# A change to a kernel

A Trainium2 kernel in raw Bass. Each change is traced through the code before it is run; then its result is given, and at the end why.

## The inputs

From the reference program:

~~~python
D_MODEL = 1024
BATCH = 1
SEQ = 256
DEPTH = 2
GRID_W = 64
NA_HEADS = 8
NA_HEAD_DIM = 64
NA_WIN_R = 8
NA_WIN_C = 16
NA_W = NA_HEADS * NA_HEAD_DIM
MLA_HEADS = 4
MLA_Q_RANK = 384
MLA_KV_RANK = 256
MLA_NOPE = 128
MLA_ROPE = 64
MLA_V = 128
MLA_QK = MLA_NOPE + MLA_ROPE
MLA_W = MLA_HEADS * MLA_V
GQA_HEADS = 8
GQA_KV_HEADS = 2
GQA_HEAD_DIM = 64
GQA_WINDOW = 128
GQA_Q_W = GQA_HEADS * GQA_HEAD_DIM
GQA_KV_W = GQA_KV_HEADS * GQA_HEAD_DIM
BLOCK = 128
N_BRANCH = 3
D_FF = 2816
CONV_W = 3
ROPE_THETA = 10000.0
EPS = 1e-6
NEG_INF = -1e30
IN_SPLITS = (3 * NA_W, MLA_Q_RANK, MLA_KV_RANK, MLA_ROPE, GQA_Q_W, 2 * GQA_KV_W, N_BRANCH * D_MODEL)
IN_W = 3 * NA_W + MLA_Q_RANK + MLA_KV_RANK + MLA_ROPE + GQA_Q_W + 2 * GQA_KV_W + N_BRANCH * D_MODEL
DEEPNORM_ALPHA = (2 * DEPTH) ** 0.25
DEEPNORM_BETA = (8 * DEPTH) ** -0.25
LN_EPS = 1e-5
ROPE_THETA_2 = 500000.0
ROPE_FRACTION = 4
RWKV_HEAD_DIM = 64
RWKV_DIM = D_MODEL // 2
RWKV_HEADS = RWKV_DIM // RWKV_HEAD_DIM
def setup_inputs(seed=0):
    out = dict(first_inputs(seed))
    for name, value in second_inputs(seed + 1).items():
        if name != "x":
            out[name + "_2"] = value
    return out
def setup_inputs(seed=0):
    import zlib
    import numpy as np
    out = dict(_drawn_inputs(seed))
    spreads = {}
    factors = {'b_gate': 8.0,
     'na_rpb': 3.345,
     'mla_qa_g': 8.0,
     'mla_kva_g': 6.646,
     'gqa_sink': 8.0,
     'ab_w_up_2': 8.0,
     'ab_a0_2': 8.0,
     'ab_k_k_2': 59.435,
     'ab_k_a_2': 23.604,
     'ab_lnx_g_2': 28.43,
     'ab_lnx_b_2': 26.437}
    for name, (base, spread) in spreads.items():
        noise = np.random.default_rng([zlib.crc32(name.encode()), seed]).standard_normal(out[name].shape)
        drawn = base * np.exp(spread * noise) if base else spread * noise
        out[name] = __import__('jax').numpy.asarray(drawn.astype(out[name].dtype))
    for name, factor in factors.items():
        out[name] = (out[name] * factor).astype(out[name].dtype)
    return out
~~~

## The kernel

This version passes the check below. Parts that the changes do not touch are left out, as marked.

~~~python
from contextlib import ExitStack
import numpy as np
import concourse.bass as bass
from concourse import mybir
F32 = mybir.dt.float32
F32R = mybir.dt.float32r
ALU = mybir.AluOpType
ACT = mybir.ActivationFunctionType
AX = mybir.AxisListType
P = 128
T = 256
D = 1024
DFF = 2816
BIG = 1e30
KAPPA = float(np.exp(np.float32(-0.5)))
ALPHA = float(4.0 ** 0.25)
UNIT = 2048
NRAW, NHI, NLO, AHEAD_HI, AHEAD_LO = 3, 4, 3, 3, 2
NSCR = 4
HALF = 512
def shape_constants():
    i = np.arange(P)
    tok = np.arange(T)
    c = {}
    c["ident"] = np.eye(P)
    c["ones"] = np.ones((P, P))
    c["half"] = (i[:, None] // 64 == i[None, :] // 64) * 1.0
    def rope(dim, rot, theta, width):
        half = rot // 2
        f = i % width
        if dim == rot:
            inv = 1.0 / (np.float32(theta) ** (np.arange(0, dim, 2, dtype=np.float32) / np.float32(dim)))
        else:
            inv = np.float32(theta) ** (-np.arange(half, dtype=np.float32) / np.float32(half))
        ang = tok.astype(np.float32)[None, :] * inv.astype(np.float32)[f % half][:, None]
        cs = np.where((f < rot)[:, None], np.cos(ang), 1.0)
        sn = np.where((f < rot)[:, None], np.sin(ang), 0.0)
        perm = np.zeros((P, P))
        for m in range(P):
            if f[m] < half:
                perm[m + half, m] = -1.0
            elif f[m] < rot:
                perm[m - half, m] = 1.0
        return cs, sn, perm
    c["cos1"], c["sin1"], c["perm1"] = rope(64, 64, 10000.0, 64)
    c["cos2"], c["sin2"], c["perm2"] = rope(128, 32, 500000.0, 32)
    def both(ok):
        m = np.where(ok, 0.0, BIG)
        return np.concatenate([m[0:P], m[P:T]], axis=1)
    q, k = tok[:, None], tok[None, :]
    c["gmask"] = both(np.abs(q - k) <= 128)
    c["causal"] = both(k <= q)
    c["dil0"] = both((k <= q) & (q - k <= 128))
    c["dil1"] = both((k <= q) & ((q - k) % 4 == 0))
    c["dil2"] = both((k <= q) & ((q - k) % 16 == 0))
    a = i % 64
    j = np.arange(64)
    for n in range(6):
        m = 1 << n
        t, s = a[:, None], j[None, :]
        c[f"lev{n}"] = ((t // (2 * m) == s // (2 * m)) & (t % (2 * m) >= m) & (s % (2 * m) < m)) * 1.0
    c["strict"] = (j[None, :] > a[:, None]) * 1.0
    c["incl"] = (j[None, :] >= a[:, None]) * 1.0
    c["id64"] = (j[None, :] == a[:, None]) * 1.0
    c["eps"] = np.tile(np.array([[1e-6, 1e-5, 64e-5, 0.0]]), (P, 1))
    return c
CONST1 = ["ident", "ones", "half", "eps"]
CONST_A = ["cos1", "sin1", "perm1", "gmask"]
CONST_M = ["cos2", "sin2", "perm2", "causal"]
CONST_W = ["lev0", "lev1", "lev2", "lev3", "lev4", "lev5", "strict", "incl", "id64"]
CONST_D = ["cos2", "sin2", "perm2", "dil0", "dil1", "dil2"]
def pack(names, c):
    at, cols, n = {}, [], 0
    for name in names:
        at[name] = (n, c[name].shape[1])
        cols.append(c[name])
        n += c[name].shape[1]
    return at, np.ascontiguousarray(np.concatenate(cols, axis=1).astype(np.float32))
def param_list():
    out = []
# ... lines 81 to 96 left out
    at, n = {}, 0
    for key, name, _ in param_list():
        w = -(-PARAM_LEN[name] // P)
        at[key] = n
# ... lines 101 to 104 left out
class Signals:
    def __init__(self, nc, stack, tag, table):
        self.nc, self.stack, self.tag, self.table = nc, stack, tag, table
# ... lines 108 to 112 left out
    def up(self, name, *what, by=1):
        self.count[name] = self.count.get(name, 0) + by
        assert what not in self.named, what
        self.named[what] = (name, self.count[name])
        return self.sem(name)
    def same(self, what, as_):
        self.named[what] = self.named[as_]
    def at(self, *what):
        if self.table is None:
            return None, 0
        name, n = self.table[what]
        return self.sem(name), n
# ... lines 125 to 131 left out
    def wait_ge(self, sem, n):
        if n > 0 and n > self.done.get(sem.name, 0):
            self.done[sem.name] = n
            self.e.wait_ge(sem, n)
class Banks:
    def __init__(self, tiles, sig):
        self.tiles, self.sig = tiles, sig
        self.rings, self.at, self.of, self.back = {}, {}, {}, [0] * 8
        self.taken, self.takes = [0] * 8, 0
    def assign(self, **rings):
        self.rings, self.at = {k: sorted(r, key=lambda b: self.taken[b]) for k, r in rings.items()}, {k: 0 for k in rings}
    def take(self, w, key, ring="lin", readers=1):
        r = self.rings[ring]
        b = r[self.at[ring] % len(r)]
        self.at[ring] += 1
        self.takes += 1
        self.taken[b] = self.takes
        self.of[key] = b
        w.wait_ge(self.sig.sem(f"free{b}"), self.back[b])
        self.back[b] += readers
        self.sig.named[("free", key)] = (f"free{b}", self.back[b])
        return self.tiles[b]
    def full(self, key):
        return self.sig.up(f"full{self.of[key]}", "full", key)
    def tile(self, key):
        return self.tiles[self.of[key]]
    def free(self, key):
        return self.sig.sem(f"free{self.of[key]}")
class Job:
    def __init__(self, key, name, layer, rows, tiles, x, per_unit=None, kpart=None, xk=None, together=False, readers=1):
        self.key, self.name, self.layer, self.rows, self.tiles, self.x = key, name, layer, list(rows), tiles, x
# ... lines 163 to 166 left out
        self.together, self.readers = together, readers
class Split:
    def __init__(self, hi, lo, key, by_tokens=False):
        self.hi, self.lo, self.key, self.by_tokens = hi, lo, key, by_tokens
# ... lines 171 to 175 left out
def program(nc, dram, places, before):
# ... lines 177 to 179 left out
    up, at = sig.up, sig.at
# ... lines 181 to 188 left out
    banks = Banks([top.enter_context(nc.psum_tensor(f"{tag}_ps{b}", [P, 512], F32)) for b in range(8)], sig)
    raw = ring(top, "wraw", NRAW, [P, UNIT])
# ... lines 191 to 210 left out
    def par_col(key, j=0):
# ... lines 212 to 217 left out
    def weights_sp(e, w):
        off = 0
        for u in range(len(units)):
# ... lines 221 to 226 left out
            e.dma_start(raw[u % NRAW][:, 0:n], src).then_inc(up(f"w{u % NRAW}", "raw", u, by=16), 16)
            off += P * n
    def split_hi(e, w, u):
        n = unit_cols(u)
        w.wait_ge(*at("raw", u))
        if u >= NHI:
            w.wait_ge(*at("unit", u - NHI))
        e.activation(whi[u % NHI][:, 0:n], raw[u % NRAW][:, 0:n], ACT.Copy).then_inc(up("w_hi", "whi", u))
    def split_lo(e, w, u):
# ... lines 236 to 240 left out
        e.tensor_tensor(wlo[u % NLO][:, 0:n], raw[u % NRAW][:, 0:n], hi.bitcast(F32), ALU.subtract).then_inc(up("w_lo", "wlo", u))
# ... lines 242 to 252 left out
        units.append((job.name, job.layer, tuple(rows), tuple(int(c) for c in cols)))
# ... lines 254 to 258 left out
        if job.key not in unit_of:
# ... lines 260 to 271 left out
    def three(e, w, job, out, u, q, k, c0, n, last, sem=None):
# ... lines 273 to 281 left out
    def tile_pe(e, w, job, j):
        if job.together and j == 1:
            return
        here = begin(job, j)
        if job.together and j == 0:
            (u, ks, _, ng), = here
            outs = [banks.take(w, (job.key, i), readers=job.readers)[:, 0:T] for i in range(ng)]
# ... lines 289 to 297 left out
        out = banks.take(w, (job.key, j), readers=job.readers)[:, 0:T]
# ... lines 299 to 308 left out
    def wide_pe(e, w, job, j):
        bank = banks.take(w, (job.key, j))
# ... lines 311 to 329 left out
    def row_pe(e, w, job, j, pi, tb, q0=0, q1=None, ring="lin"):
        u, ks, _, _ = begin(job, j)[pi]
        x, key, n = job.x, (job.key, j, tb), len(job.tiles[j])
        q1 = len(ks) if q1 is None else q1
        if pi == 0 and q0 == 0:
            banks.take(w, key, ring)
# ... lines 336 to 364 left out
    def back_pe(e, w, rows_job, rows, job, j):
        bank = banks.take(w, (job.key, j))
# ... lines 367 to 384 left out
    def stat_pe(e, w, src, k, n, values):
        if k == 0:
            s = w.next("sums")
            if s:
                w.wait_ge(*at("stat_read", s - 1))
        i = w.next("sq")
        w.wait_ge(*at("sq", i))
        out = banks.tiles[STAT]
        kinds = [(0, src), (2, sqs[i % 2])] if values else [(2, sqs[i % 2])]
        first = k == 0
        for c, x in kinds:
            for tb in range(2):
                ins = e.matmul(out[:, c + tb:c + tb + 1], x[:, tb * P:tb * P + P], ones[:, 0:1], start=first, stop=k == n - 1 and c + tb == 3)
                first = False
        ins.then_inc(up("stat", "stat", i))
        if k == n - 1:
            sig.same(("stats", w.count["sums"] - 1), ("stat", i))
    def spread_pe(e, w, c, key, need):
        bank = banks.take(w, key)
# ... lines 404 to 407 left out
    def root_act(e, w, n):
        i = w.next("norm")
        w.wait_ge(*at("stats", i))
        e.activation(nst[:, 0:2], banks.tiles[STAT][:, 2:4], ACT.Sqrt, bias=eps_rms, scale=1.0 / (n * P)).then_inc(up("root", "root", i))
        sig.same(("stat_read", i), ("root", i))
    def root_dve(e, w):
        i = w.next("norm")
        w.wait_ge(*at("root", i))
        e.reciprocal(nst[:, 2:4], nst[:, 0:2]).then_inc(up("rinv", "rinv", i))
# ... lines 417 to 419 left out
    def rms_dve(e, w, src, n, gkey, lo, hi, key, keep=None):
# ... lines 421 to 441 left out
    def rms_act(e, w, n, hi, key, keep=None):
# ... lines 443 to 446 left out
    def rms_pool(e, w, n, lo, hi, key, keep=None):
# ... lines 448 to 453 left out
    def res_dve(e, w, job, j, tb, scale, need=None):
# ... lines 455 to 458 left out
        if scale == 1.0:
            e.tensor_tensor(x, x, out, ALU.add).then_inc(banks.free((job.key, j, tb)))
        else:
            e.scalar_tensor_tensor(x, x, scale, out, ALU.mult, ALU.add).then_inc(banks.free((job.key, j, tb)))
    def rms_sum_act(e, w, key, j, tb, need):
# ... lines 464 to 470 left out
        if j == 0:
            e.activation(s[:, 2:3], s[:, 0:1], ACT.Identity, bias=eps_rms, scale=1.0 / D).then_inc(up("sums", key, "sum0", tb))
        else:
            w.wait_ge(*at(key, "sum0", tb))
            e.activation(s[:, 3:4], s[:, 1:2], ACT.Sqrt, bias=s[:, 2:3], scale=1.0 / D).then_inc(up("x_root", key, "root", tb))
# ... lines 476 to 499 left out
    def ln_scale_act(e, w, key, tb):
        s = tst[:, tb, :]
        w.wait_ge(*at(key, "offset", tb))
        e.activation(x_half(1, tb), x_half(1, tb), ACT.Identity, bias=s[:, 5:6], scale=s[:, 4:5]).then_inc(up("x_n_act", key, "xn", 1, tb))
    def turn_x_pe(e, w, key, kind, tb):
        for q in range(4):
            bank = banks.take(w, ("xt", key, tb, q))
# ... lines 507 to 545 left out
    def gains_act(e, w, n):
# ... lines 547 to 549 left out
        e.dma_start(gains[:, 0:k, :], dram["gains"][:, n, 0:k, :]).then_inc(up("ld_g", "gains", n, by=16), 16)
# ... lines 551 to 585 left out
        for n, (j, tb) in enumerate(row_done(job)):
            ahead_to(e, w, split_hi, begun[(job.key, 0)][-1] + AHEAD_HI if n < 2 and len(begun[(job.key, 0)]) > 1 else last + AHEAD_HI if n == 3 else last - 1 + AHEAD_HI)
            if n == (2 if len(begun[(job.key, 0)]) > 1 else 0):
                e.activation(nst[:, 12:13], eps_rms, ACT.Sqrt)
            if kind == "rms":
                rms_sum_act(e, w, key, j, tb, ("free", (job.key, j, tb)))
            elif j == 1:
                ln_root_act(e, w, key, tb)
                if kind == "ln":
                    ln_scale_act(e, w, key, tb)
            if j == 1 and kind != "last":
                h_act(e, w, key, tb)
    def end_dve(e, w, job, key, kind, gkey, bkey, scale, need=None):
        last = last_unit(job)
        for n, (j, tb) in enumerate(row_done(job)):
            ahead_to(e, w, split_lo, begun[(job.key, 0)][-1] + AHEAD_LO if n < 2 and len(begun[(job.key, 0)]) > 1 else last + AHEAD_LO if n == 3 else last - 1 + AHEAD_LO)
            res_dve(e, w, job, j, tb, scale, need)
            if kind != "rms":
                ln_stats_dve(e, w, key, j, tb, ("free", (job.key, j, tb)))
            if j == 1:
                if kind == "rms":
                    rms_diag_dve(e, w, key, tb)
                elif kind == "ln":
                    ln_scale_dve(e, w, key, tb)
                if kind == "last":
                    result_dve(e, w, key, 4, tb)
                else:
                    h_dve(e, w, key, gkey, bkey, tb)
    class Turning:
        def __init__(self, key, ctx, cos, sin, perm, table):
            self.key, self.cos, self.sin, self.perm, self.table = key, cos, sin, perm, table
            self.raw, self.tmp = ring(ctx, "zrot", 2, [P, T]), ring(ctx, "trot", 2, [P, T])
    def rot_pe(e, w, job, j, tn):
        tile_pe(e, w, job, j)
        if job.together and j < 2:
            return
        if j:
            turn_pe(e, w, job, j - 1, tn)
    def turn_pe(e, w, job, j, tn):
        if job.together and j == 1:
            turn_pe(e, w, job, -1, tn)
        j = 0 if j == -1 else j
        n = w.next(tn.key)
        bank = banks.take(w, ("perm", job.key, j))
        w.wait_ge(*at("free", (job.key, j)))
        w.wait_ge(*at(*tn.table))
        e.matmul(bank[:, 0:T], tn.perm, tn.raw[n % 2][:, :], start=True, stop=True).then_inc(banks.full(("perm", job.key, j)))
    def rot_act(e, w, job, j, tn):
        ahead_act(e, w, job, j)
        n = w.next(tn.key)
        if n >= 2:
            w.wait_ge(*at("turned", tn.key, n - 2))
        w.wait_ge(*at("full", (job.key, j)))
        e.activation(tn.raw[n % 2][:, :], banks.tile((job.key, j))[:, 0:T], ACT.Copy).then_inc(banks.free((job.key, j)))
    def rot_dve(e, w, job, j, tn, place):
        ahead_dve(e, w, job, j)
        if job.together and j < 2:
            return
        if j:
            turn_dve(e, w, job, j - 1, tn, place)
    def turn_dve(e, w, job, j, tn, place):
        if job.together and j == 1:
            turn_dve(e, w, job, -1, tn, place)
        j = 0 if j == -1 else j
        n = w.next(tn.key)
        z, tmp = tn.raw[n % 2][:, :], tn.tmp[n % 2][:, :]
        dst, scale = place(j)
        w.wait_ge(*at("full", ("perm", job.key, j)))
        e.scalar_tensor_tensor(tmp, banks.tile(("perm", job.key, j))[:, 0:T], scale, tn.sin, ALU.mult, ALU.mult).then_inc(banks.free(("perm", job.key, j)))
        e.scalar_tensor_tensor(z, z, scale, tn.cos, ALU.mult, ALU.mult).then_inc(up("rot_cos", "cos", tn.key, n))
        w.wait_ge(*at("free", ("perm", job.key, j)))
        w.wait_ge(*at("cos", tn.key, n))
        e.tensor_tensor(dst, z, tmp, ALU.add).then_inc(up("rot", "turned", tn.key, n))
        sig.same(("rotated", job.key, j), ("turned", tn.key, n))
    class Gathering:
        def __init__(self, key, ctx, cos, sin, perm, table, tmp, jobs):
            self.key, self.cos, self.sin, self.perm, self.table, self.tmp, self.jobs = key, cos, sin, perm, table, tmp, jobs
            self.four = ring(ctx, "four", 2, [P, T])
        def group(self, job, q):
            n = sum(len(x.tiles) // 4 for x in self.jobs[:self.jobs.index(job)]) + q
            return n, self.four[n % 2], self.tmp[n % 2][:, :]
    def gather_pe(e, w, job, j, tn):
        tile_pe(e, w, job, j)
        if j and j % 4 == 0:
            four_pe(e, w, job, j // 4 - 1, tn)
    def four_pe(e, w, job, q, tn):
        n, four, _ = tn.group(job, q)
        bank = banks.take(w, ("perm", job.key, q))
        w.wait_ge(*at("free", (job.key, 4 * q + 3)))
        w.wait_ge(*at(*tn.table))
        e.matmul(bank[:, 0:T], tn.perm, four[:, :], start=True, stop=True).then_inc(banks.full(("perm", job.key, q)))
    def gather_act(e, w, job, j, tn, place):
        ahead_act(e, w, job, j)
        n, four, _ = tn.group(job, j // 4)
        dst, scale = place(j)
        r = slice(32 * (j % 4), 32 * (j % 4) + 32)
        ps = banks.tile((job.key, j))
        w.wait_ge(*at("full", (job.key, j)))
        e.activation(dst, ps[:, 0:T], ACT.Copy, scale=scale)
        if n >= 2:
            w.wait_ge(*at("turned", tn.key, n - 2))
        e.activation(four[r, :], ps[0:32, 0:T], ACT.Copy, scale=scale).then_inc(banks.free((job.key, j)))
    def gather_dve(e, w, job, j, tn, place):
        ahead_dve(e, w, job, j)
        if j and j % 4 == 0:
            four_dve(e, w, job, j // 4 - 1, tn, place)
    def four_dve(e, w, job, q, tn, place):
        n, four, tmp = tn.group(job, q)
        w.wait_ge(*at("full", ("perm", job.key, q)))
        e.tensor_tensor(tmp, banks.tile(("perm", job.key, q))[:, 0:T], tn.sin, ALU.mult).then_inc(banks.free(("perm", job.key, q)))
        e.tensor_tensor(four[:, :], four[:, :], tn.cos, ALU.mult).then_inc(up("rot_cos", "cos", tn.key, n))
        w.wait_ge(*at("free", ("perm", job.key, q)))
        w.wait_ge(*at("cos", tn.key, n))
        for g in range(4):
            r = slice(32 * g, 32 * g + 32)
            ins = e.tensor_tensor(place(4 * q + g)[0][0:32, :], four[r, :], tmp[r, :], ALU.add)
        ins.then_inc(up("rot", "turned", tn.key, n))
        for g in range(4):
            sig.same(("rotated", job.key, 4 * q + g), ("turned", tn.key, n))
    class Attn:
        def __init__(self, key, heads, s_ring, t_ring, small, pairs=None):
# ... lines 707 to 712 left out
    def scores_pe(e, w, a, i):
        h = a.heads[i]
        for g in range(a.ng):
            bank = banks.take(w, (a.key, "s", i, g), "att")
# ... lines 717 to 726 left out
        for what in h["tables"]:
# ... lines 728 to 784 left out
    def scores_act(e, w, a, i):
# ... lines 786 to 788 left out
        for g in range(a.ng):
# ... lines 790 to 794 left out
            for qb in range(2):
                src = S if h["masks"] is not None else banks.tile((k, "s", i, g))
                acc = st[:, c, 2 + qb:3 + qb] if a.ng == 1 else st[:, c, 6 + 2 * g + qb:7 + 2 * g + qb]
                ins = e.activation(S[:, o:o + ww[qb]], src[:, o:o + ww[qb]], ACT.Exp, bias=st[:, c, qb:qb + 1], scale=1.0 if h["plus"] else -1.0, accum_out=acc)
# ... lines 799 to 804 left out
        if h["sink"] is not None:
            for qb in range(2):
                ins = e.activation(st[:, c, 6 + qb:7 + qb], h["sink"], ACT.Exp, bias=st[:, c, qb:qb + 1], scale=-1.0)
# ... lines 808 to 815 left out
    def headturn_pe(e, w, a, i):
        h, S = a.heads[i], a.buf(i, 0)
        bank = banks.take(w, (a.key, "t", i), "att")
# ... lines 819 to 831 left out
    def values_pe(e, w, a, i):
        h, TT = a.heads[i], a.t_ring[i % len(a.t_ring)]
        bank = banks.take(w, (a.key, "v", i), "att")
        w.wait_ge(*at("free", (a.key, "t", i)))
        for what in h["vneeds"]:
# ... lines 837 to 853 left out
    def pair_scores_pe(e, w, a, n):
        bb = [banks.take(w, (a.key, "s", i, 0), "att") for i in two(n)]
# ... lines 856 to 861 left out
    def pair_values_pe(e, w, a, n):
        hh = [a.heads[i] for i in two(n)]
        bank = banks.take(w, (a.key, "v", n), "att")
# ... lines 865 to 933 left out
    class Mixer:
        def __init__(self, l):
            self.l = l
            H = Split(Hh, Hl, f"n1{l}", True)
            with ExitStack() as s1:
# ... lines 939 to 951 left out
                self.tn = Turning(f"mix{l}", s1, CA("cos1"), CA("sin1"), CA("perm1"), ("cA", l))
                with ExitStack() as s2:
                    self.bias = sb(s2, "bias", [P, 8, 2, T])
                    self.Q, self.K, self.V = sb(s2, "naQ", [P, 4, T]), sb(s2, "naK", [P, 4, T]), sb(s2, "naV", [P, 2, 512])
                    self.cq, self.ck = sb(s2, "cq", [P, 3, T]), sb(s2, "ck", [P, 2, T])
# ... lines 957 to 961 left out
            self.q = Job(f"na_q{l}", "w_in", l, range(8), pieces(0, 512), H, together=True)
# ... lines 963 to 969 left out
            self.rot = Job(f"rot{l}", "w_in", l, range(8), tiles + pieces(2752, 2880), H)
# ... lines 971 to 973 left out
            self.uqr = Job(f"uqr{l}", "mla_w_uq", l, range(3), tiles, self.cqs, per_unit=2)
# ... lines 975 to 1010 left out
            for h in range(4):
                heads.append(head(widths=[T, T], d=P,
                                  needs=[("free", (self.uq.key, h)), ("free", (self.uk.key, h)), ("rotated", self.uqr.key, h // 2), ("rotated", self.rot.key, 0)],
# ... lines 1014 to 1016 left out
            for c in range(4):
                pairs.append(halves(self.gq[:, c, :], self.gk))
                for g in range(2):
                    h = c + 4 * g
                    heads.append(head(masks=[[gm[:, 0:T], gm[:, T:2 * T]]], widths=[T, T], d=64, sink=self.nsink[:, h:h + 1],
                                      needs=[("rotated", self.rot.key, 1 + c), ("rotated", self.rot.key, 5)], tables=[("cA", l), ("nsink", l)],
                                      v=lambda kb, g=g: self.gv[:, kb, 64 * g:64 * g + 64], vneeds=[("free", ("gvt", l))], out=(self.ys[2], c, 1)))
            self.mg_heads = Attn(f"mg{l}", heads, S_ring, T_ring, small, pairs)
            fill = [("lat", j) for j in range(5)] + [("latk",)] + [("rot", j) for j in range(6)] + [("vg",), ("vg_turn",)]
            self.first, fill = pair_steps(4, fill, 1, 2)
            self.first += fill
            gates_brs = lambda br: [(w, br, j + d) for j in range(0, 8, 2) for w in ("gate", "br") for d in range(2)]
            self.second, fill = pair_steps(6, gates_brs(0) + gates_brs(1), 2, 3)
            self.rest = fill + gates_brs(2)
        def place(self, j):
            if j == 0:
                return self.kp[:, :], 1.0
            if j < 5:
                return self.gq[:, j - 1, :], -0.125
            return self.gk[:, :], 1.0
        def place_uq(self, j):
            return self.qp[:, j, :], -(192.0 ** -0.5)
        def pe(self, e, w):
            banks.assign(lin=ALL, att=ALL)
            first_rows_pe(e, w, self.v, f"n1{self.l}", "rms")
            for j in range(4):
                tile_pe(e, w, self.q, j)
            for j in range(4):
                tile_pe(e, w, self.k, j)
            banks.assign(lin=SOME, att=ATT)
            for what, *i in self.first:
                if what in ("scores", "turns", "weights", "values"):
                    pair_pe(e, w, self.na, what, *i)
# ... lines 1050 to 1070 stand in the diff
                else:
                    bank = banks.take(w, ("gvt", self.l))
                    w.wait_ge(*at("free", (self.vg.key, 0)))
                    for tb in range(2):
                        ins = e.transpose(bank[:, tb * P:tb * P + P], self.gvt[:, tb * P:tb * P + P], ident)
                    ins.then_inc(banks.full(("gvt", self.l)))
            banks.assign(lin=ALL, att=ALL)
            for j in range(2):
                rot_pe(e, w, self.uqr, j, self.tn)
            turn_pe(e, w, self.uqr, 1, self.tn)
            for j in range(4):
                tile_pe(e, w, self.uq, j)
            for j in range(4):
                tile_pe(e, w, self.uk, j)
            for b in row_blocks(self.uv):
                row_pe(e, w, self.uv, *b)
            banks.assign(lin=SOME, att=ATT)
            for what, *i in self.second:
                if what in ("scores", "turns", "weights", "values"):
                    pair_pe(e, w, self.mg_heads, what, *i)
                elif what == "gate":
                    tile_pe(e, w, self.gates[i[0]], i[1])
                else:
                    tile_pe(e, w, self.brs[i[0]], i[1])
            banks.assign(lin=ALL, att=ALL)
            for what, br, j in self.rest:
                tile_pe(e, w, self.gates[br] if what == "gate" else self.brs[br], j)
            end_pe(e, w, self.out, f"n2{self.l}", "rms")
        def act(self, e, w):
            l = self.l
            first_rows_act(e, w, self.v, self.V)
            for j in range(4):
                ahead_act(e, w, self.q, j)
                w.wait_ge(*at("full", (self.q.key, j)))
                e.mul(self.Q[:, j, :], banks.tile((self.q.key, j))[:, 0:T], 0.125).then_inc(banks.free((self.q.key, j)))
            for j in range(4):
                ahead_act(e, w, self.k, j)
            for what, *i in self.first:
                if what in ("scores", "turns", "weights", "values"):
                    pair_act(e, w, self.na, what, *i)
                elif what == "lat":
                    j, = i
                    ahead_act(e, w, self.lat, j)
                    dst = self.cq[:, j, :] if j < 3 else self.ck[:, j - 3, :]
                    w.wait_ge(*at("full", (self.lat.key, j)))
# ... lines 1116 to 1131 stand in the diff
                    e.activation(self.gvt[:, :], banks.tile((self.vg.key, 0))[:, 0:T], ACT.Copy).then_inc(banks.free((self.vg.key, 0)))
                else:
                    w.wait_ge(*at("full", ("gvt", l)))
                    e.activation(self.gv[:, :, :], banks.tile(("gvt", l))[:, 0:T].rearrange("p (a c) -> p a c", a=2), ACT.Copy).then_inc(banks.free(("gvt", l)))
            for j in range(2):
                rot_act(e, w, self.uqr, j, self.tn)
            for j in range(4):
                ahead_act(e, w, self.uq, j)
                w.wait_ge(*at("full", (self.uq.key, j)))
                e.mul(self.qn[:, j, :], banks.tile((self.uq.key, j))[:, 0:T], -(192.0 ** -0.5)).then_inc(banks.free((self.uq.key, j)))
            for j in range(4):
                ahead_act(e, w, self.uk, j)
            ahead_act(e, w, self.uv, 0)
            for tb in range(2):
                row_act(e, w, self.uv, 0, tb, self.vm[:, tb, :])
            for what, *i in self.second:
                if what in ("scores", "turns", "weights", "values"):
                    pair_act(e, w, self.mg_heads, what, *i)
                else:
                    self.branch_act(e, w, what, *i)
            for what, *i in self.rest:
                self.branch_act(e, w, what, *i)
            end_act(e, w, self.out, f"n2{l}", "rms")
        def bias_sp(self, e, w, rq):
            l = self.l
            w.wait_ge(*at("full", ("xt", f"n1{l}", 1, 3)))
            src = dram["rpb"][l, :, :, 3 - rq:7 - rq, :].rearrange("p h r c -> p h (r c)")
            r2, qb = rq % 2, rq // 2
            e.dma_start(self.bias[64 * r2:64 * r2 + 64, :, qb, :], src).then_inc(up(f"ld_b{rq}", "rpb", l, rq, by=16), 16)
        def tables_sp(self, e, w):
            w.wait_ge(*at("full", ("xt", f"n1{self.l}", 1, 3)))
            e.dma_start(self.cA[:, :], dram["cA"]).then_inc(up("ld_A", "cA", self.l, by=16), 16)
        def loads_sp(self):
            return [lambda e, w, rq=rq: self.bias_sp(e, w, rq) for rq in range(4)] + [self.tables_sp]
        def branch_act(self, e, w, what, br, j):
            job = self.gates[br] if what == "gate" else self.brs[br]
            ahead_act(e, w, job, j)
            if what == "gate":
                i = 8 * br + j
                if i >= NSCR:
                    w.wait_ge(*at("gate_free", self.l, i - NSCR))
                w.wait_ge(*at("full", (job.key, j)))
                e.activation(scr[i % NSCR][:, :], banks.tile((job.key, j))[:, 0:T], ACT.Sigmoid, bias=par_col(f"b_gate{self.l}", i)).then_inc(banks.free((job.key, j)))
            elif br == 2:
                w.wait_ge(*at("gate_free", self.l, 16 + j))
                e.activation(self.y0[:, j, :], self.mg[:, j, :], ACT.Copy).then_inc(up("m_hi", self.merged.key, "hi", j))
        def dve(self, e, w):
            l = self.l
            ahead_dve(e, w, self.v, 0)
            for j in range(4):
                ahead_dve(e, w, self.q, j)
            for j in range(4):
                ahead_dve(e, w, self.k, j)
                w.wait_ge(*at("full", (self.k.key, j)))
                e.tensor_copy(self.K[:, j, :], banks.tile((self.k.key, j))[:, 0:T]).then_inc(banks.free((self.k.key, j)))
            for what, *i in self.first:
                if what in ("scores", "turns", "weights", "values"):
                    pair_dve(e, w, self.na, what, *i)
# ... lines 1190 to 1205 stand in the diff
            for j in range(2):
                rot_dve(e, w, self.uqr, j, self.tn, self.place_uq)
            turn_dve(e, w, self.uqr, 1, self.tn, self.place_uq)
            for j in range(4):
                ahead_dve(e, w, self.uq, j)
            for j in range(4):
                ahead_dve(e, w, self.uk, j)
                w.wait_ge(*at("full", (self.uk.key, j)))
                e.tensor_copy(self.kn[:, j, :], banks.tile((self.uk.key, j))[:, 0:T]).then_inc(banks.free((self.uk.key, j)))
            ahead_dve(e, w, self.uv, 0)
            for what, *i in self.second:
                if what in ("scores", "turns", "weights", "values"):
                    pair_dve(e, w, self.mg_heads, what, *i)
                elif what in ("gate", "br"):
                    self.branch_dve(e, w, what, *i)
            for what, *i in self.rest:
                self.branch_dve(e, w, what, *i)
            end_dve(e, w, self.out, f"n2{l}", "rms", f"norm2_g{l}", None, 1.0)
        def branch_dve(self, e, w, what, br, j):
            job = self.gates[br] if what == "gate" else self.brs[br]
            ahead_dve(e, w, job, j)
            if what == "gate":
                return
            i = 8 * br + j
            g, m, out = scr[i % NSCR][:, :], self.mg[:, j, :], banks.tile((job.key, j))[:, 0:T]
            w.wait_ge(*at("free", (self.gates[br].key, j)))
            w.wait_ge(*at("full", (job.key, j)))
            if br == 0:
                e.tensor_tensor(m, g, out, ALU.mult).then_inc(banks.free((job.key, j)))
                sig.same(("gate_free", self.l, i), ("free", (job.key, j)))
                return
            e.tensor_tensor(g, g, out, ALU.mult).then_inc(banks.free((job.key, j)))
            if br == 2:
                w.wait_ge(*at(self.merged.key, "hi", j))
                e.tensor_tensor(self.y1[:, j, :], m, self.y0[:, j, :].bitcast(F32), ALU.subtract).then_inc(up("m_lo", self.merged.key, "lo", j))
        def pool(self, e, w):
            l = self.l
            w.wait_ge(*at("full", ("xt", f"n1{l}", 1, 3)))
            o_s = atP[0][f"sink{l}"]
            e.tensor_scalar(self.nsink[:, :], par[:, o_s:o_s + 8], -1.0, None, ALU.mult).then_inc(up("zeros", "nsink", l))
            rms_pool(e, w, 3, self.cqs.lo, self.cqs.hi, self.cqs.key)
            rms_pool(e, w, 2, self.cks.lo, self.cks.hi, self.cks.key)
            for what, br, j in [s for s in self.second + self.rest if s[0] == "br"]:
                if br:
                    i = 8 * br + j
                    w.wait_ge(*at("free", (self.brs[br].key, j)))
                    w.wait_ge(*at("gate_free", l, i - 8))
                    e.tensor_tensor(self.mg[:, j, :], self.mg[:, j, :], scr[i % NSCR][:, :], ALU.add).then_inc(up("merge", "gate_free", l, i))
    class Ffn:
        def __init__(self, l):
            self.l = l
            with ExitStack() as s1:
                fh, fl = sb(s1, "fh", [P, 22, T], F32R), sb(s1, "fl", [P, 22, T], F32R)
                self.ab = ring(s1, "ab", 4, [P, 2, T])
                self.rows = sb(s1, "rows", [P, 2, HALF])
            self.f = Split(fh, fl, f"f{l}")
            tiles = []
            for m in range(22):
                tiles += [np.arange(P * m, P * m + P), np.arange(DFF + P * m, DFF + P * m + P)]
            self.up_ = Job(f"up{l}", "w_up", l, range(8), tiles, Split(Hh, Hl, f"n2{l}", True))
            self.first = Job(f"first{l}", "w_up", l, range(8), [np.concatenate(tiles[0:4])], Split(Hh, Hl, f"n2{l}", True), per_unit=1, kpart=4)
            self.order = [2, 0, 1] + list(range(3, 22))
            self.down = Job(f"down{l}", "w_down", l, range(22), HALVES, self.f, per_unit=1, kpart=4)
            self.next = f"n1{l + 1}" if l == 0 else "nf", f"norm1_g{l + 1}" if l == 0 else "final_g"
        def pe(self, e, w):
            banks.assign(lin=EVERY, att=EVERY)
            first_rows_pe(e, w, self.first, f"n2{self.l}", "rms")
            for m in self.order:
                for g in range(2):
                    if m < 2:
                        back_pe(e, w, self.first, self.rows, self.up_, 2 * m + g)
                    else:
                        tile_pe(e, w, self.up_, 2 * m + g)
            end_pe(e, w, self.down, self.next[0], "rms")
        def act(self, e, w):
            l, k = self.l, self.f.key
            first_rows_act(e, w, self.first, self.rows)
            for p in range(23):
                if p < 22:
                    m = self.order[p]
                    for g in range(2):
# ... lines 1287 to 1291 left out
                        e.activation(self.ab[p % 4][:, g, :], banks.tile((self.up_.key, j))[:, 0:T], ACT.Identity,
                                     bias=par_col(f"conv_b{l}", f), scale=par_col(f"conv1_{l}", f)).then_inc(up("conv", "conv", l, j))
# ... lines 1294 to 1387 left out
    class Rwkv:
        def __init__(self, key):
            H = Split(Hh, Hl, key, True)
# ... lines 1391 to 1402 left out
                    T_ring = [spare[:, 0:384], sb(s2, "T", [P, 384])]
# ... lines 1404 to 1422 left out
            self.z = Job("z", "ab_w_in_2", 0, range(8), [zcols[j] for j in self.order], H, together=True)
# ... lines 1424 to 1507 left out
        def prep_pe(self, e, w, s):
# ... lines 1509 to 1511 left out
            if 1 <= s <= 4:
                for c in ((0, 1), (2, 3))[(s - 1) % 2]:
                    cc = slice(P * c, P * c + P)
                    if s < 3:
                        bank = banks.take(w, ("lw", c))
# ... lines 1517 to 1519 left out
                    else:
                        bank = banks.take(w, ("la", c))
                        w.wait_ge(*at("z", 12))
                        e.matmul(bank[:, 0:T], lora[64:128, 0, cc], Z[64:128, 12, 1:T + 1], start=True, stop=True).then_inc(banks.full(("la", c)))
            elif s == 5:
                bank = banks.take(w, ("kk2",))
# ... lines 1526 to 1530 left out
            elif s == 7:
                for tb in range(2):
                    bank = banks.take(w, ("kkr", tb))
# ... lines 1534 to 1538 left out
            elif s in (12, 13):
                for c in ((0, 1), (2, 3))[s - 12]:
                    cc = slice(P * c, P * c + P)
                    bank = banks.take(w, ("lg", c))
# ... lines 1543 to 1545 left out
            elif s in (14, 15):
                c2 = s - 14
                bank = banks.take(w, ("bon", c2))
# ... lines 1549 to 1555 left out
        def turn_tokens_pe(self, e, w, key, src):
            for tb in range(2):
                bank = banks.take(w, ("tok", key, tb))
# ... lines 1559 to 1561 left out
        def prep_act(self, e, w, s):
# ... lines 1563 to 1583 left out
            elif s == 6:
                w.wait_ge(*at("cs"))
                e.activation(ex, cs, ACT.Exp, scale=-KAPPA).then_inc(up("decay", "ex"))
                w.wait_ge(*at("cs_before"))
                e.activation(sg, sg, ACT.Exp, scale=-KAPPA).then_inc(up("decay", "ex_before"))
            elif s == 7:
                w.wait_ge(*at("end"))
                w.wait_ge(*at("FC1"))
                e.activation(self.FC[:, :, 0:3], self.end[:, :, 0:3], ACT.Exp, scale=-KAPPA).then_inc(up("decay", "FC"))
                e.activation(cs, cs, ACT.Exp, scale=KAPPA).then_inc(up("decay", "ex_inv"))
# ... lines 1594 to 1708 left out
        def rows_of(self, c2, par, turned):
            r = 64 * (c2 ^ par if turned else c2)
            return slice(r, r + 64)
        QUADS = [(0, 0), (1, 1), (0, 1), (1, 0)]
        def quads_pe(self, e, w, key, tbk, lhs, rhs, from_turned, to_turned, *needs):
            bb = [banks.take(w, (key, tbk, par)) for par in range(2)]
# ... lines 1715 to 1733 left out
        def ends_pe(self, e, w, c):
            bank = banks.take(w, ("bk", c))
# ... lines 1736 to 1745 left out
        def query_pe(self, e, w, tbk):
            BH, KH, AR = self.BH, self.KH, self.AR
            bb = [banks.take(w, ("tr", tbk, par)) for par in range(2)]
# ... lines 1749 to 1766 left out
        def source_pe(self, e, w, c):
            tbk, c2 = c // 2, c % 2
            r = slice(64 * c2, 64 * c2 + 64)
            bank = banks.take(w, ("g", c))
# ... lines 1771 to 1780 left out
        def norm_pe(self, e, w, tb, s):
            tt = slice(P * tb, P * tb + P)
            yv, sv, g8 = self.KH[:, :, tt], self.sq[:, :, tt], self.gst[:, tb, :]
            if s == 0:
                bank = banks.take(w, ("ymean", tb))
                w.wait_ge(*at("free", ("by", 2 * tb + 1)))
                w.wait_ge(*at("free", ("by", 2 * tb)))
                e.matmul(bank[:, :], half, yv, start=True, stop=True).then_inc(banks.full(("ymean", tb)))
            elif s == 1:
                bank = banks.take(w, ("yvar", tb))
# ... lines 1791 to 1794 left out
            elif s == 2:
                bank = banks.take(w, ("yroot", tb))
# ... lines 1797 to 1801 left out
        def norm_act(self, e, w, tb, s):
            tt = slice(P * tb, P * tb + P)
            yv, sv, g8 = self.KH[:, :, tt], self.sq[:, :, tt], self.gst[:, tb, :]
            if s == 1:
# ... lines 1806 to 1808 left out
                e.activation(g8, banks.tile(("yvar", tb))[:, 0:8], ACT.Sqrt, bias=eps_gn, scale=1.0 / 64).then_inc(banks.free(("yvar", tb)))
# ... lines 1810 to 1891 left out
        def scan_pe(self, e, w):
            BH, KH, AR, S = self.BH, self.KH, self.AR, self.S
            bb = [banks.take(w, ("tn", par)) for par in range(2)]
# ... lines 1895 to 1905 left out
            for tbk in range(2):
                bb = [banks.take(w, ("ta", tbk, par)) for par in range(2)]
# ... lines 1908 to 1926 left out
            for c in range(4):
# ... lines 1928 to 1937 left out
                by = banks.take(w, ("by", c))
                if c:
                    for f in range(4):
                        for par in range(2):
                            r = slice(64 * par, 64 * par + 64)
                            e.matmul(by[r, 64 * f:64 * f + 64], S[r, f, :], AR[r, f, c, 1, :], start=f == 0, stop=False)
                for s in self.beside_chunk(c, 0):
                    self.norm_pe(e, w, 0, s)
                bu = [banks.take(w, ("u", c, par)) for par in range(2)]
# ... lines 1947 to 1962 left out
                if c < 3:
                    bs = banks.take(w, ("bs", c))
# ... lines 1965 to 1971 left out
                for f in range(4):
                    for par in range(2):
                        v = P * f + 64 * par
                        ins = e.matmul(by[64 * par:64 * par + 64, 64 * f:64 * f + 64], self.VU[:, c, v:v + 64], self.RKB[:, par, tbk, f, c2, :],
                                       start=c == 0 and f == 0, stop=f == 3)
                ins.then_inc(banks.full(("by", c)))
# ... lines 1978 to 1995 left out
        def lora_sp(self, e, w):
            w.wait_ge(*at("full", ("xt", "nf", 1, 3)))
            e.dma_start(self.lora[:, :, :], dram["lora"]).then_inc(up("ld_l", "lora", by=16), 16)
        def tables_sp(self, e, w):
            e.dma_start(self.cM[:, :], dram["cM"]).then_inc(up("ld_M", "cM", by=16), 16)
        def masks_sp(self, e, w):
            e.dma_start(self.cW, dram["cW"]).then_inc(up("ld_W", "cW", by=16), 16)
        def loads_sp(self):
            return [self.lora_sp, self.tables_sp, self.masks_sp]
        def scan_act(self, e, w):
# ... lines 2006 to 2016 left out
            for c in range(4):
# ... lines 2018 to 2026 left out
                w.wait_ge(*at("full", ("by", c)))
                e.activation(self.KH[:, :, 64 * c:64 * c + 64], self.by_f(("by", c)), ACT.Copy).then_inc(banks.free(("by", c)))
# ... lines 2029 to 2051 left out
                e.tensor_tensor(flat(XX[:, par]), banks.tile(("tn", par))[:, :].rearrange("p (g i) -> p g i", g=8), wide("lev0", 8), ALU.mult).then_inc(banks.free(("tn", par)))
# ... lines 2053 to 2123 left out
    class Dilated:
        def __init__(self, key):
            H = Split(Hh, Hl, key, True)
            with ExitStack() as s1:
# ... lines 2128 to 2134 left out
                self.qk = [Job(f"diqk{hg}", "c_w_in_2", 0, range(8), [np.arange(D * g + P * h, D * g + P * h + P) for h in range(4 * hg, 4 * hg + 4) for g in range(4)],
                               H, together=hg == 0) for hg in range(2)]
# ... lines 2137 to 2159 left out
            for i in range(11):
                self.steps += [("scores", (i,))] if i < 8 else []
                for late in range(2):
# ... lines 2163 to 2165 left out
                    if i < 7:
                        to = due[i + 1] if late else (due[i] + due[i + 1]) // 2
                        self.steps += fill[made:to]
                        made = max(made, to)
# ... lines 2170 to 2220 left out
        def turns_sp(self, e, w):
            w.wait_ge(*at("full", ("xt", "l20", 1, 3)))
            n_t = atD["dil0"][0]
            e.dma_start(self.cD[:, 0:n_t], dram["cD"][:, 0:n_t]).then_inc(up("ld_Dt", "cDt", by=16), 16)
        def masks_sp(self, e, w):
            n_t = atD["dil0"][0]
            e.dma_start(self.cD[:, n_t:], dram["cD"][:, n_t:]).then_inc(up("ld_D", "cD", by=16), 16)
# ... lines 2228 to 2265 left out
        banks.assign(lin=ALL, att=ALL)
# ... lines 2267 to 2318 left out
    def sync_program(e):
        w = Waits(e)
        e.dma_start(c1[:, :], dram["c1"]).then_inc(up("ld_c", "c1", by=16), 16)
        for tb in range(2):
            e.dma_start(X[:, tb, :], dram["x"][:, tb, :]).then_inc(up(f"ld_x{tb}", "x", tb, by=16), 16)
        e.dma_start(par[:, :], dram["par"]).then_inc(up("ld_p", "par", by=16), 16)
        for stage, job in ((mixers[0], mixers[0].q), (mixers[1], mixers[1].q), (rwkv, rwkv.z), (dil, dil.qk[0])):
# ... lines 2326 to 2328 left out
        for tb in range(2):
            for j in range(2):
                w.wait_ge(*at("result", j, tb))
                e.dma_start(dram["out"][:, tb, HALF * j:HALF * j + HALF], x_half(j, tb)).then_inc(up(f"st{j}{tb}", "stored", j, tb, by=16), 16)
# ... lines 2333 to 2355 left out
    return np.concatenate(parts, axis=1).reshape(-1)
def lay_params(inputs):
    cols = []
    for key, name, idx in param_list():
# ... lines 2360 to 2366 left out
    return np.ascontiguousarray(np.concatenate(cols, axis=1))
# ... lines 2368 to 2414 left out
~~~

## The check

Each version is built for the chip and then run in the instruction-level simulator with its race detector on. The run must end, and the outputs must be finite and agree with the reference within bounds. A version can fail by a data race, a semaphore race, a deadlock, NaN or inf, wrong values, a read of memory that it has not written, or a refusal by the build. The simulator fills memory that was never written with NaN and refuses most reads of bytes that still belong to an earlier tile. The race detector takes semaphore waits and drains, with what follows from them, as order. Queue order serves between TensorE's matmuls and transposes, except in the row-tile case below; on another engine it does not order a compute instruction's write after an earlier compute instruction's read, whatever the distance. It also counts as data races, when nothing orders them, two engines on one PSUM bank and 32-partition quadrant, reads included; two matmuls from different row tiles of one tiling mode into one bank and quadrant; and two Pool instructions in which different Q7 cores both read or both write the same 16 partitions, the cores being counted from each operand's start partition. A wait on an engine's compute instruction covers its earlier compute instructions. Most reads of SBUF or PSUM bytes last written under another tensor's name are refused, padding included.

## Change 1, to the kernel above

~~~diff
--- before.py
+++ after.py
@@ -1050,21 +1050,21 @@
                 elif what == "lat":
                     j, = i
                     tile_pe(e, w, self.lat, j)
-                    if j in (1, 2):
-                        stat_pe(e, w, self.cq[:, j - 1, :], j - 1, 3, False)
-                    if j == 2:
+                    if j in (2, 3):
+                        stat_pe(e, w, self.cq[:, j - 2, :], j - 2, 3, False)
+                    if j == 3:
                         stat_pe(e, w, self.cq[:, 2, :], 2, 3, False)
-                    if j == 3:
+                    if j == 4:
                         rms_pe(e, w)
-                    if j == 4:
-                        stat_pe(e, w, self.ck[:, 0, :], 0, 2, False)
                 elif what == "latk":
-                    stat_pe(e, w, self.ck[:, 1, :], 1, 2, False)
+                    stat_pe(e, w, self.ck[:, 0, :], 0, 2, False)
                 elif what == "rot":
                     j, = i
-                    if j == 0:
+                    if j == 1:
                         rms_pe(e, w)
                     rot_pe(e, w, self.rot, j, self.tn)
+                    if j == 0:
+                        stat_pe(e, w, self.ck[:, 1, :], 1, 2, False)
                 elif what == "vg":
                     tile_pe(e, w, self.vg, 0)
                     turn_pe(e, w, self.rot, 5, self.tn)
@@ -1116,16 +1116,16 @@
                     e.activation(dst, banks.tile((self.lat.key, j))[:, 0:T], ACT.Copy).then_inc(banks.free((self.lat.key, j)))
                     w.wait_ge(*at("free", (self.lat.key, j)))
                     square_act(e, w, dst)
-                    if j == 2:
+                    if j == 3:
                         root_act(e, w, 3)
-                    if j == 3:
+                    if j == 4:
                         rms_act(e, w, 3, self.cqs.hi, self.cqs.key)
-                elif what == "latk":
-                    root_act(e, w, 2)
                 elif what == "rot":
-                    if i[0] == 0:
+                    if i[0] == 1:
                         rms_act(e, w, 2, self.cks.hi, self.cks.key)
                     rot_act(e, w, self.rot, *i, self.tn)
+                    if i[0] == 0:
+                        root_act(e, w, 2)
                 elif what == "vg":
                     ahead_act(e, w, self.vg, 0)
                     w.wait_ge(*at("full", (self.vg.key, 0)))
@@ -1190,16 +1190,16 @@
                 elif what == "lat":
                     j, = i
                     ahead_dve(e, w, self.lat, j)
-                    if j == 2:
+                    if j == 3:
                         root_dve(e, w)
-                    if j == 3:
+                    if j == 4:
                         rms_dve(e, w, self.cq, 3, f"mla_qa_g{l}", self.cqs.lo, self.cqs.hi, self.cqs.key)
-                elif what == "latk":
-                    root_dve(e, w)
                 elif what == "rot":
-                    if i[0] == 0:
+                    if i[0] == 1:
                         rms_dve(e, w, self.ck, 2, f"mla_kva_g{l}", self.cks.lo, self.cks.hi, self.cks.key)
                     rot_dve(e, w, self.rot, *i, self.tn, self.place)
+                    if i[0] == 0:
+                        root_dve(e, w)
                 elif what == "vg":
                     ahead_dve(e, w, self.vg, 0)
                     turn_dve(e, w, self.rot, 5, self.tn, self.place)
~~~

### Trace

1. The hunks in order.
 - PE `lat`: stat calls for cq slices 0, 1 and 2 move to trips 2, 3 and 3 (were 1, 2, 2). `rms_pe` moves from trip 3 to 4. They touch bank `STAT`, `sqs` and semaphores "stat", "sq".
 - PE `latk`: now takes the ck slice 0 stat, k=0.
 - PE `rot`: `rms_pe` moves from trip 0 to 1; the ck slice 1 stat goes after `rot_pe` of trip 0.
 - ACT: `root_act(3)` goes to lat 3, `rms_act` to lat 4, the `latk` branch disappears, `root_act(2)` goes after `rot_act` of trip 0, the second `rms_act` before `rot_act` of trip 1. These touch `nst[:, 0:2]`, `STAT` columns 2:4, `cqs.hi`, `cks.hi`.
 - DVE: the same shifts for `root_dve` and `rms_dve`, on `nst[:, 2:4]`, ck and cq.

2. Is each slice still counted once and under the right k? PE lat 2: `self.cq[:, j - 2, :], j - 2` gives k=0. Lat 3 gives k=1, then the separate call gives k=2. `latk` gives ck k=0, and rot 0 gives ck k=1 with n=2. With `values` False, `kinds` is `[(2, sqs[i % 2])]`, so only the squares matter. The PE "sq" counter runs 0,1,2,3,4, and `square_act` runs on ACT at lat 0 to 4, in the order cq0, cq1, cq2, ck0, ck1. The pairing agrees.

3. Does accumulation in `STAT` survive the spread? For k=0 the first matmul has `start=first`, true on column 2 only; column 3 follows with start False. The Trainium skill's PSUM page says the starting matmul clears the written bits of the whole bank over its quadrants, so column 3 overwrites at k=0 and both columns add afterwards. Between k=0 and k=1 of ck, PE now does the rot 0 tile, which goes through `banks.take` and not through `tiles[STAT]`. Ring lists `ALL` and `SOME` are left out, but the old code too had tiles between stat calls (lat 2 between k=0 and k=1), and those rings are not edited.

4. Can the two-slot `sqs` ring be overwritten early, or lock? The body of `square_act` is left out; two slots call for sq i to follow stat i-2. Run by hand:
 - ACT lat 2, sq 2: needs stat 0. PE issues stat 0 at lat 2, after the lat 2 tile, needing sq 0 from ACT lat 0.
 - ACT lat 3, sq 3: needs stat 1. PE lat 3 issues it before stat 2 and it needs sq 1.
 - PE stat 2 at lat 3 needs sq 2 from ACT lat 2.
 - ACT lat 4, sq 4: needs stat 2, issued at PE lat 3.
 - Layer 1, sq 5 at lat 0 needs stat 3 (`latk` of layer 0), and sq 6 needs stat 4 (rot 0).
 No PE trip waits for a later ACT trip, so there is no cycle here, even though the gap has used up the whole ring depth.

5. First root. PE lat 3 ends with k == n-1 at stat 2, so `sig.same(("stats", 0), ("stat", 2))`. ACT lat 3: copy, `square_act`, then `root_act` with `w.wait_ge(*at("stats", i))`. The square before it waits only for stat 1, which PE issues earlier. DVE lat 3 then runs `root_dve`, waiting root 0. PE lat 4 reaches `rms_pe` after tile 4. All three chains run forward.

6. Second sum. PE `latk`: s=1, so it waits `stat_read` 0, aliased to root 0 at ACT lat 3. So the PE write of `STAT` follows the ACT read of it; no bank conflict. After rot 0's stat 4, `stats` 1 exists. ACT rot 0: `rot_act` waits the rot 0 tile, issued before stat 4 on PE, then `root_act` waits stat 4. DVE rot 0: `rot_dve` does its `ahead_dve` and, since j is 0, no turning; then `root_dve` waits root 1. PE rot 1 starts with `rms_pe`. No cycle. The divisors `1.0 / (n * P)` still receive 3 then 2.

7. The removed `latk` branches on ACT and DVE: does the item now fall into another branch? ACT's chain ends in `else`, which handles the `gvt` transpose and waits for `("full", ("gvt", l))`. The diff deletes `elif what == "latk":` on ACT along with its body. The chain there is then pair steps, `lat`, `rot`, `vg`, `else`. An ACT `("latk",)` item therefore matches none of the named branches and reaches `else`: it waits for `at("full", ("gvt", l))` and then copies `banks.tile(("gvt", l))` into `self.gv`.

8. What does that give on ACT? The fill list is `lat` 0 to 4, `latk`, `rot` 0 to 5, `vg`, `vg_turn`. At `latk` ACT stops until the gvt transpose is full. PE produces that in its own `else`, at `vg_turn`, the last fill item, and before it waits `("free", (self.vg.key, 0))`, which ACT gives only in its `vg` branch, after `latk`. PE also needs, on its way, root 1 and rot frees from ACT's rot items. ACT waits on PE's last item, and PE waits on ACT's later ones: a cycle.

9. Could the wait be empty or skipped? `Waits.wait_ge` skips only when n is 0 or already seen. `at` returns `None, 0` while `self.table` is None, which is a first counting pass; in the real pass the table holds the named count. In layer 0, gvt full is a positive count on a `full{b}` semaphore, and `done` could only skip it if ACT had already waited for that bank to reach as high a count. The gvt fill is later than every tile ACT has waited for by then. The wait stands.

10. Could the build stop earlier? In the counting pass ACT's `latk` reads `banks.tile(("gvt", l))`, which needs `self.of[key]`; if PE is traced first, the key is there. The order of tracing is in left-out lines. The ACT op would increment `banks.free` twice, through instructions without `up`, so the `named` assert is not touched. On DVE the chain printed ends at `elif what == "vg"`, without `else`, so `latk` is simply passed over there.

11. PE's own stat and rms moves close in steps 4 to 6. What remains is ACT held at `latk` in layer 0 on every schedule: even if PE reaches rot 1, `rms_pe` there needs the second reciprocal, which needs root 1, which ACT has not issued. The forecast is a deadlock, certain rather than dependent on timing, with a small chance that an unseen tracing order turns it into a failure in the build instead.

Verdict before the run: it deadlocks (chance of passing: 3 in 100).

### Result

The version deadlocked.

~~~text
DeadlockException: Deadlock detected!
simulate(): machine quiescent with 26 timeline(s) still parked — deadlock:
  core 0 I-12614: parked on SemWait { wait: SyncWait { sync_type: semaphore, id: 121, ant_name: Some("b_full2"), wait_mode: sem_ge_imm, wait_value: Some(10), wait_reg: None }, receive_overhead_ns: 8 }
  core 0 I-15292: parked on SemWait { wait: SyncWait { sync_type: semaphore, id: 165, ant_name: Some("b_root"), wait_mode: sem_ge_imm, wait_value: Some(2), wait_reg: None }, receive_overhead_ns: 7 }
[cut]
~~~

## Trying a fix

Steps 7 to 9 found it: with ACT's `latk` branch gone, that item falls into `else` and waits for `gvt`, likely `b_full2` at 10. `b_root` at 2 is DVE's second `root_dve`. The message is cut. The `else` must be bound to `vg_turn`.

~~~diff
--- before.py
+++ after.py
@@ -1131,5 +1131,5 @@
                     w.wait_ge(*at("full", (self.vg.key, 0)))
                     e.activation(self.gvt[:, :], banks.tile((self.vg.key, 0))[:, 0:T], ACT.Copy).then_inc(banks.free((self.vg.key, 0)))
-                else:
+                elif what == "vg_turn":
                     w.wait_ge(*at("full", ("gvt", l)))
                     e.activation(self.gv[:, :, :], banks.tile(("gvt", l))[:, 0:T].rearrange("p (a c) -> p a c", a=2), ACT.Copy).then_inc(banks.free(("gvt", l)))
~~~

ACT now passes over `latk`, reaches rot 0 and issues the second root, and copies `gvt` only once, at `vg_turn`. PE still names `latk` before its `else`, and DVE has no `else`, so neither needs a change. What remains is the moved statistics schedule: the two-slot `sqs` ring, the bank rings and the reuse of `nst`. Steps 4 to 6 close for the printed lines; the bodies left out of `rms_pe` and `square_act` could still hide a wait or a race. Chance of passing: 89 in 100.

The patched version passed the check.

The patched version passed, in the simulator only; it was not run on a chip. It cures the fault: `gvt` is copied at `vg_turn`, after PE's transpose, and the moved statistics stay as the change set them. No wait is added and no overlap given up. The run does not show who parked: "`b_root` at 2 is DVE's second `root_dve`" is a likely reading, as the message names no engine. PE's printed `else` still follows a named `latk`.

## Why change 1 failed

The rule comes from the code: an item that matches no named branch in ACT's chain reaches the final `else`. `fill` still issues `("latk",)`. In the kernel before the change, ACT's `elif what == "latk":` kept that item out of the same `else`.

A chip would be harmed too: these are unsatisfiable semaphore waits, which the Trainium skill's page on debugging hangs gives as a usual kernel-level cause. Not run there.

The trace in hindsight. The forecast was right. Step 7 decided it by following `latk` into ACT's `else`, and step 8 closed the cycle through the vg free.

Step 4 rested on the left-out body of `square_act`. Step 11's "PE reaches rot 1" is a guess, since `pair_steps` and `rms_pe` are left out and the printed message lines do not name PE's position.

The deadlock settles step 10's doubt about an earlier stop, since the build gave a program. The patched version keeps the moves that steps 2 to 6 examined and passes, so no second fault lay behind the first under this check.

To carry over. When a change deletes a branch from an if/elif chain that dispatches on step names, check whether the list still issues that name and whether the chain ends in an `else` that will take it. Check each engine's chain separately: here ACT's ended in `else` and DVE's printed chain did not.
